# A change to a kernel

A Trainium2 kernel in raw Bass. Each change is traced through the code before it is run; then its result is given, and at the end why.

## The inputs

From the reference program:

~~~python
D_MODEL = 1024
BATCH = 1
SEQ = 256
DEPTH = 2
GRID_W = 64
CTX_LEN = 256
D_MIX = D_MODEL
GROUP_W = D_MIX // 4
GLA_HEADS = 4
GLA_DV = GROUP_W // GLA_HEADS
GLA_DK = GLA_DV // 2
GLA_QK_W = GLA_HEADS * GLA_DK
GLA_GATE_RANK = 16
GLA_GATE_NORM = 16.0
GLA_CHUNK = 64
CONF_WIDTH = 31
SC_WIDTH = 3
POOL_WINDOWS = (2, 4, 8, 16)
POOL_GROUPS = 4
POOL_GW = GROUP_W // POOL_GROUPS
N_GROUPS = 4
EXPERTS_PER_GROUP = 8
N_EXPERTS = N_GROUPS * EXPERTS_PER_GROUP
TOP_K_INNER = 2
D_EXPERT = D_MODEL // 2
MOE_BLOCK = 256
NORM_EPS = 1e-6
IN_SPLITS = (GLA_QK_W, GLA_QK_W, GROUP_W, GROUP_W, GLA_GATE_RANK, GLA_GATE_RANK,
             2 * GROUP_W, GROUP_W, GROUP_W, GROUP_W, GROUP_W)
N_IN = 2 * GLA_QK_W + 2 * GLA_GATE_RANK + 8 * GROUP_W
kernel_name = 'hybrid_parallel_group_flow_block'
_drawn_inputs = setup_inputs
def setup_inputs(seed: int = 0) -> dict:
    key = jax.random.key(seed)
    keys = iter(jax.random.split(key, 32))
    def rnd(shape, scale):
        return jax.random.normal(next(keys), shape, jnp.float32) * scale
    L, D = DEPTH, D_MODEL
    return {
        'x': rnd((BATCH, SEQ, D), 1.0),
        'c': rnd((BATCH, D), 1.0),
        'ctx': rnd((BATCH, CTX_LEN, D), 1.0),
        'c_ctx': rnd((D,), 1.0),
        'w_mod': rnd((L, D, 6 * D), 0.5 * D ** -0.5),
        'b_mod': rnd((L, 6 * D), 0.02),
        'g_norm1': 1.0 + rnd((L, D), 0.05),
        'g_norm2': 1.0 + rnd((L, D), 0.05),
        'w_in': rnd((L, D, N_IN), D ** -0.5),
        'gla_w_gate_f': rnd((L, GLA_GATE_RANK, GLA_QK_W), GLA_GATE_RANK ** -0.5),
        'gla_b_gate_f': rnd((L, GLA_QK_W), 0.1),
        'gla_w_gate_b': rnd((L, GLA_GATE_RANK, GLA_QK_W), GLA_GATE_RANK ** -0.5),
        'gla_b_gate_b': rnd((L, GLA_QK_W), 0.1),
        'gla_g_out': 1.0 + rnd((L, GROUP_W), 0.05),
        'conf_w_dw': rnd((L, CONF_WIDTH, GROUP_W), CONF_WIDTH ** -0.5),
        'conf_b_dw': rnd((L, GROUP_W), 0.02),
        'conf_ln_g': 1.0 + rnd((L, GROUP_W), 0.05),
        'conf_ln_b': rnd((L, GROUP_W), 0.02),
        'sc_w_dw': rnd((L, SC_WIDTH, GROUP_W), SC_WIDTH ** -0.5),
        'pool_w': rnd((L, POOL_GROUPS, POOL_GW, POOL_GW), POOL_GW ** -0.5),
        'pool_scale': 1.0 + rnd((L, GROUP_W), 0.1),
        'w_out': rnd((L, D_MIX, D), D_MIX ** -0.5),
        'router_w_group': rnd((L, D, N_GROUPS), D ** -0.5),
        'router_b_group': rnd((L, N_GROUPS), 0.01),
        'router_w_expert': rnd((L, D, N_EXPERTS), D ** -0.5),
        'router_b_expert': rnd((L, N_EXPERTS), 0.01),
        'expert_w_in': rnd((L, N_EXPERTS, D, 2 * D_EXPERT), D ** -0.5),
        'expert_w_out': rnd((L, N_EXPERTS, D_EXPERT, D), D_EXPERT ** -0.5),
        'g_final': 1.0 + rnd((D,), 0.05),
    }
def setup_inputs(seed=0):
    import zlib
    import numpy as np
    out = dict(_drawn_inputs(seed))
    spreads = {}
    factors = {'c_ctx': 2.983,
     'gla_w_gate_f': 2.752,
     'gla_b_gate_f': 5.475,
     'gla_w_gate_b': 3.403,
     'gla_b_gate_b': 8.0,
     'gla_g_out': 5.184,
     'conf_b_dw': 5.134,
     'conf_ln_g': 5.796,
     'conf_ln_b': 21.34,
     'router_b_group': 14.404,
     'router_b_expert': 21.91,
     'pool_scale': 3.177}
    for name, (base, spread) in spreads.items():
        noise = np.random.default_rng([zlib.crc32(name.encode()), seed]).standard_normal(out[name].shape)
        drawn = base * np.exp(spread * noise) if base else spread * noise
        out[name] = jnp.asarray(drawn.astype(out[name].dtype))
    for name, factor in factors.items():
        out[name] = (out[name] * factor).astype(out[name].dtype)
    return out
~~~

## The kernel

This version passes the check below. Parts that the changes do not touch are left out, as marked.

~~~python
import numpy as np
from contextlib import ExitStack
import concourse.bass as bass
from concourse import mybir
ALU = mybir.AluOpType
ACT = mybir.ActivationFunctionType
F32 = mybir.dt.float32
BF16 = mybir.dt.bfloat16
I32 = mybir.dt.int32
U32 = mybir.dt.uint32
AX_X = mybir.AxisListType.X
P = 128
D = 1024
KT = D // P
DEPTH = 2
SEQ = 256
CTX = 256
XT_TILES = SEQ // P
TILES = (SEQ + CTX) // P
GRID_W = 64
ROWS = SEQ // GRID_W
GROUP_W = D // 4
HEADS = 4
# ... lines 24 to 27 left out
GATE_NORM = 16.0
# ... lines 29 to 33 left out
N_IN = 2 * QK_W + 2 * RANK + 8 * GROUP_W
NG = 4
# ... lines 36 to 41 left out
QTR = D // 4
# ... lines 43 to 45 left out
V_CB, V_LG, V_LB, V_SC, V_PS = CONF_K, CONF_K + 1, CONF_K + 2, CONF_K + 3, CONF_K + 3 + SC_K
# ... lines 47 to 51 left out
PADW = 8
PX = GRID_W + 2 * PADW
POOL_X = ROWS * PX
POOL_N = POOL_X + CTX + 2 * PADW
def in_chunks(name, a):
# ... lines 57 to 60 left out
    if name == "w_in":
        rows = a.reshape(DEPTH, KT, P, N_IN).transpose(0, 2, 1, 3)
        return np.concatenate([rows[:, :, :, u:v].reshape(DEPTH, -1) for u, v in WIN], axis=1)
# ... lines 64 to 67 left out
    return a
def layer_tiles(l):
    return XT_TILES if l == DEPTH - 1 else TILES
# ... lines 71 to 77 stand in the diff
                    ("inv", 2 * POOL_N)):
        CONST_COLS[name] = (at, n)
# ... lines 80 to 86 stand in the diff
    c = np.zeros((P, CONST_N), np.float32)
    def put(name, v):
        a, n = CONST_COLS[name]
# ... lines 90 to 92 left out
    put("ident", j == i)
    put("ones", 1.0)
    put("before", j < i)
# ... lines 96 to 99 left out
    put("sel", (j % 32) == np.arange(2)[None, :])
# ... lines 101 to 115 left out
    key = np.tile(np.arange(P, dtype=np.float32)[:, None], (1, DEPTH))
# ... lines 117 to 126 left out
    inv = np.zeros((P, 2, POOL_N), np.float32)
# ... lines 128 to 164 left out
def scan_jobs(l, opened):
    readers = {"mod": "A", "next": "A", "o": "AD", "ty": "A", "out": "D", "pre": "D"}
    jobs = []
    for name, *args in gla_steps(l):
# ... lines 169 to 176 left out
        elif name == "pre" and opened:
            jobs.append((("out", *args), "D"))
        elif name != "pre" and not (name == "out" and opened):
            jobs.append(((name, *args), readers[name]))
    return jobs
def psum_jobs(l, opened=False):
    nt = layer_tiles(l)
    jobs = []
    norms = [(("norm", 0, k), "AD"[k % 2]) for k in range(KT)]
# ... lines 186 to 193 stand in the diff
    jobs += [(("vec",), "D")]
    jobs += [(("scb", 0), "A"), (("scb", 1), "A"), (("scc", 0), "A"), (("scc", 1), "A")]
    jobs += [(("scx", 0), "D"), (("scx", 1), "D"), (("pool", 0), "A"), (("pool", 1), "A")]
    jobs += [(("z",), "A")]
    jobs += [(("zw", 0), "AD"), (("zw", 1), "AD"), (("mean",), "D")]
    jobs += [(("g", t), "A") for t in range(nt)]
    jobs += [(("var",), "A")]
    jobs += [(("mod", 4), "A"), (("mod", 5), "A")]
    jobs += [(("cum", i), "A") for i in range(4)] + [(("dec",), "A")] + turned_jobs("modT", 2)
    jobs += [(("qkv", 0), "A"), (("pm", 0), "D"), (("pm", 1), "D"), (("qkv", 1), "A")]
    jobs += [(("mod", 6), "A"), (("mod", 7), "A"), (("qkv", 2), "A")] + turned_jobs("modT", 3) + [(("qkv", 3), "A")]
    jobs += [(("mod", 8), "A"), (("mod", 9), "A")]
    jobs += [(("tq", 0), "A"), (("tk", 0), "A")] + turned_jobs("modT", 4) + [(("tq", 1), "A"), (("tk", 1), "A")]
# ... lines 207 to 234 left out
        for key in order:
# ... lines 236 to 272 left out
def build(nc, t_in, out):
    ctx = ExitStack()
    with ctx:
        def sb(name, shape, dt=F32):
            return ctx.enter_context(nc.sbuf_tensor(name, shape, dt))
        def sem(name):
            return ctx.enter_context(nc.semaphore(name))
        SLOT = 4 * D
        ring = sb("ring", [P, 6 * SLOT])
        X = sb("resid", [P, TILES, D])
# ... lines 283 to 295 left out
        cst = sb("cst", [P, TAIL + TAIL_N])
# ... lines 297 to 301 left out
        modv = sb("modv", [P, 2, 2, 2, KT])
# ... lines 303 to 314 left out
        banks = ctx.enter_context(nc.psum_tensor("bank", [P, 8, 512], F32))
# ... lines 316 to 324 left out
        def bc(ap, axis, n):
            v = ap.unsqueeze(axis)
            shape = list(v.shape)
            shape[axis] = n
            return v.broadcast_to(shape)
        ident = const("ident")
        ones = const("ones")
# ... lines 332 to 342 left out
        aT = actT[:, :].rearrange("p (k t) -> p k t", k=KT)
# ... lines 344 to 365 left out
        sel = work[:, 1536:2048]
# ... lines 367 to 408 left out
        oneh = work[:, 4096:5120].rearrange("p (n s) -> p n s", s=P)
        rows2 = work[:, 5120:6144].rearrange("p (n w b) -> p n w b", w=2, b=MAX_BLOCKS)
        made, read_a, read_d = sem("made"), sem("read_a"), sem("read_d")
# ... lines 412 to 418 stand in the diff
        s_bg = sem("first_bias_gain_rows_loaded")
        s_quarter = sem("quarter_of_first_modulation_ready")
        s_even, s_odd = sem("even_chunks_modulated"), sem("odd_chunks_modulated")
# ... lines 422 to 463 left out
        b_gath = [[sem(f"b_gathered{l}_{b}") for b in range(2)] for l in range(DEPTH)]
# ... lines 465 to 472 left out
        jobs = PsumJobs([j for l in range(DEPTH) for j in psum_jobs(l)])
        jobs.lay_out([k for l in range(DEPTH) for k, _ in psum_jobs(l, opened=True)])
        chunks = Ring()
# ... lines 476 to 483 left out
        def take(eng, l, *key):
            i = jobs.at[(l,) + key]
            eng.wait_ge(made, i + 1)
            return PS[jobs.where[(l,) + key]]
        def done(ins, who, l, *key):
            i = jobs.at[(l,) + key]
            jobs.taken[who].append(i)
            assert jobs.taken[who] == sorted(jobs.taken[who]) and jobs.upto[i][who] == len(jobs.taken[who]), key
            return ins.then_inc(read_a if who == "A" else read_d, 1)
        def got(eng, who, l, *key):
            eng.wait_ge(read_a if who == "A" else read_d, jobs.upto[jobs.at[(l,) + key]][who])
# ... lines 495 to 510 left out
        def slot_view(key):
            s, _ = chunks.where[key]
# ... lines 513 to 523 left out
        def route(dve, link, tt, ts, stt, quarter, first_tokens, l, nt):
# ... lines 525 to 566 left out
            ts(key_rows, const("ident", NE)[:, 0:NE], order_key[0:NE, :], None, ALU.mult).then_inc(s_key, 1)
# ... lines 568 to 577 left out
            ts(slots_ahead, place_of[:, 0:NE], place_of[:, NE:NE + 1], float(BLK), ALU.is_gt, ALU.mult).then_inc(s_nb, 1)
# ... lines 579 to 623 left out
                done(dve.tensor_copy(xtab[0:1, 0:3 * PLACES + 1], bank[0:1, 0:3 * PLACES + 1]), "D", l, "lists")
# ... lines 625 to 627 left out
                done(dve.tensor_copy(xrow[0:1, 0:3 * PLACES + 2], bank[0:1, 0:3 * PLACES + 2]), "D", l, "lists")
# ... lines 629 to 645 left out
            ts(gtab[:, 0:MAX_BLOCKS], f0, const("qrow"), None, ALU.add).then_inc(s_tab, 1)
# ... lines 647 to 664 left out
        def load_modulation(eng, l):
            b = t_in["b_mod"][l].rearrange("(i p k) -> p i k", p=P, k=KT)
            eng.dma_start(bmod[:, :, :], b).then_inc(s_mpar[l], 16)
            eng.dma_start(gnorm[:, :], t_in["g_norm2"][l].rearrange("(p k) -> p k", k=KT)).then_inc(s_mpar[l], 16)
        def load_params(eng, l):
# ... lines 670 to 686 left out
            for g in range(4):
                h = 64 * (g % 2)
                ld(poolw[h:h + 64, g // 2, h:h + 64], t_in["pool_w"][l, g])
            ld(wrt[:, :, 0:NE], t_in["router_w_expert"][l].rearrange("(p k) n -> p k n", k=KT))
            ld(wrt[:, :, NE:], t_in["router_w_group"][l].rearrange("(p k) n -> p k n", k=KT))
            for g in (0, 64):
                ld(rbias[g:g + NE, :], t_in["router_b_expert"][l:l + 1, :].rearrange("o n -> n o"))
                ld(rbias[g + NE:g + NE + NG, :], t_in["router_b_group"][l:l + 1, :].rearrange("o n -> n o"))
            assert n == N_PAR, n
        xg_clear = []
        block = ctx.enter_context(nc.Block())
        @block.sync
        def _(sp):
# ... lines 700 to 706 stand in the diff
                    if c == 2:
                        src = ewout[e + NE * l:e + NE * l + 1, :, 2 * h:2 * h + 2, :].rearrange("o p k n -> (o p) k n")
                    else:
                        src = ewin[e + NE * l:e + NE * l + 1, c, :, 2 * D * h:2 * D * (h + 1)]
                        src = src.rearrange("o p (k n) -> (o p) k n", k=2)
                    sp.dma_start(halves(s)[h], src).then_inc(slot_ready[s], 16)
                for local, key in enumerate(stream(l)):
                    s, _ = chunks.where[key]
                    n = key[2]
                    if local >= (2 if l else 6):
                        sp.wait_ge(slot_ready[chunks.where[stream(l)[local - 2]][0]],
                                   chunks.where[stream(l)[local - 2]][1])
                    if local >= 4:
                        before = max(i for i in range(local) if stream_slots(l)[i] == s)
                        sp.wait_ge(made, jobs.at[last_use(stream(l)[before])] + 1)
                    elif l:
                        if local == 0:
                            of_29 = blocks_before(sp, NE - 2)
                            of_30 = blocks_before(sp, NE - 1)
                        if s == 2:
                            sp.wait_ge(b_out[l - 1], of_29 + 0)
                        else:
                            sp.wait_ge(b_hid[l - 1], (of_29 if s < 2 else of_30) + 0)
                        sp.sem_inc(s_paced, 1)
                    dst = slot_view(key)
                    if key[1] == "mod":
# ... lines 733 to 735 left out
                    else:
                        src = wout[l, n].rearrange("p (k n) -> p k n", k=4)
                    if key == (0, "win", 0):
# ... lines 739 to 744 stand in the diff
                        e, c = [k for k, v in HELD[l].items() if v == 9][0]
                        held_src = ewin[e + NE * l:e + NE * l + 1, c, :, :].rearrange("o p n -> (o p) n")
                        sp.dma_start(held[:, :], held_src).then_inc(slot_ready[9], 16)
                        if l:
                            sp.wait_ge(s_xn, norm_base(l, 0) + TILES)
                            half_chunk(10, 0)
                    if key == (0, "mod", 1):
                        dst, src = first_win
                        sp.dma_start(dst[:, 4:, :], src[:, 4:, :]).then_inc(s_win0, 16)
                def expert_chunk(e, c, s):
# ... lines 755 to 760 left out
                    sp.dma_start(dst, src).then_inc(slot_ready[s], 16)
# ... lines 762 to 765 left out
                for e, c in ahead:
                    s = expert_slot(e, c)
                    key = [k for k in stream(l) if chunks.where[k][0] == s][-1] if s < 4 else None
                    if s == 5 or key == (l, "wout", 0):
                        sp.wait_ge(s_pre, l + 1)
                    elif s < 4:
                        sp.wait_ge(made, jobs.at[last_use(key)] + 1)
                    elif s == 4:
                        sp.wait_ge(made, jobs.at[(l, "o", LAYER_T[l] - 1)] + 1)
                    elif s == 8:
                        sp.wait_ge(made, jobs.at[(l, "htok", LAYER_T[l] - 1, 1)] + 1)
                    elif s == 6:
                        sp.wait_ge(s_hd, 16 * sum(LAYER_T[:l + 1]))
                        sp.wait_ge(made, jobs.at[(l, "first", 1)] + 1)
                    else:
                        sp.wait_ge(made, jobs.at[(l, "tables")] + 1)
                        sp.wait_ge(s_tab, l + 1)
                    expert_chunk(e, c, s)
                    if l + 1 == DEPTH and s == 8:
                        sp.wait_ge(s_res, sum(LAYER_T))
# ... lines 786 to 789 left out
                def refill(at, j):
# ... lines 791 to 793 left out
                    for c in range(3):
                        if isinstance(at, int) and (at, c) in HELD[l]:
                            continue
                        sp.wait_ge((b_scA, b_hid, b_out)[c][l], gone + 0)
                        sp.sem_inc(s_paced, 1)
                        expert_chunk(e, c, chunk_slot(l, j, c))
                sp.wait_ge(s_xt, l + 1)
# ... lines 801 to 806 left out
                else:
# ... lines 808 to 812 left out
                    sp.dma_start(gfin, t_in["g_final"].rearrange("(o d) -> o d", o=1).broadcast_to([P, D])).then_inc(s_gf, 16)
            for t in range(XT_TILES):
                sp.wait_ge(s_fin, t + 1)
                sp.dma_start(out[0, t * P:(t + 1) * P, :], X[:, t, :]).then_inc(s_out, 16)
            sp.wait_ge(s_out, 16 * XT_TILES)
        @block.gpsimd
        def _(pool):
# ... lines 820 to 828 left out
            for l in range(DEPTH):
# ... lines 830 to 837 left out
                def load_gates():
                    pool.wait_ge(s_gs, 16 * (2 * l + 1))
                    row = 4 * l
                    pool.dma_start(gates[:, 0:vs, :], bc(gd[row:row + vs, :], 0, P)).then_inc(s_gb, 16)
                def load_expert_gates():
                    pool.wait_ge(s_gs, 16 * (2 * l + 2))
                    row = 4 * l + 2
                    for g in range(4):
                        pool.dma_start(egate[BLK * g:BLK * (g + 1), 0:vs, :],
                                       bc(gd[row:row + vs, QTR * g:QTR * (g + 1)], 0, BLK)).then_inc(s_eg5, 16)
# ... lines 848 to 850 left out
                pool.memset(S0, 0.0).then_inc(s_setup, 1)
                if l == 0:
                    s, landed = chunks.where[(0, "mod", 1)]
# ... lines 854 to 866 stand in the diff
                    if m == 1:
                        link(pool.tensor_tensor(a[:, 4:n - 3], b[:, 2:n - 5], b[:, 6:n - 1], ALU.add))
                        link(pool.tensor_tensor(b[:, 8:n - 7], a[:, 4:n - 11], a[:, 12:n - 3], ALU.add))
                    for q in range(2 if nt == TILES else 1):
                        for h, s in ((0, a), (1, b)):
                            ph = slice(64 * h, 64 * h + 64)
# ... lines 873 to 876 left out
                            link(pool.tensor_tensor(mid(s), mid(s), mid(inv), ALU.mult))
# ... lines 878 to 902 left out
                pool.memset(sel, 0.0).then_inc(b_sel[l], 1)
# ... lines 904 to 948 left out
        def _(act):
            steps = [0]
            def link(ins):
                steps[0] += 1
                ins.then_inc(s_act, 1)
# ... lines 954 to 960 stand in the diff
                              t_in["b_mod"][l, 0:2 * D].rearrange("(r p) -> r p", p=P)).then_inc(s_bg, 16)
                act.dma_start(bg_rows[r + 2 * KT:r + 3 * KT, :],
                              t_in["g_norm1"][l].rearrange("(r p) -> r p", p=P)).then_inc(s_bg, 16)
# ... lines 964 to 967 left out
            act.wait_ge(s_cst, 16)
            act.activation(warm, const("eps"), ACT.Sqrt)
            load_modulation(act, 0)
            def mod_rows(l, n):
                bank = take(act, l, "mod", n)
                rows = msb[:, :].rearrange("p (k q) -> p k q", k=KT)[:, :, 64 * (n % 2):64 * (n % 2 + 1)]
                done(copy(rows, bank[:, :].rearrange("p (q k) -> p k q", k=KT)), "A", l, "mod", n)
            def quarter_rows(l, q, name):
                half = slice(512 * (q % 2), 512 * (q % 2 + 1))
                done(copy(msb[:, half], take(act, l, name, q)), "A", l, name, q)
            def root_of_squares(l, n, t):
# ... lines 979 to 981 left out
                    act.wait_ge(s_comb, sum(LAYER_T[:l - 1]) + t + 1)
                    act.wait_ge(s_gend, l)
                scratch = xn[:, t, :] if n else work[:, 4096 + 1024 * (t % 2):5120 + 1024 * (t % 2)]
# ... lines 985 to 991 stand in the diff
            def second_norm(l, t):
                root_of_squares(l, 1, t)
                act.wait_ge(s_rstd, norm_base(l, 1) + t + 1)
                act.activation(xn[:, t, :], X[:, t, :], ACT.Copy, scale=rstd[:, t:t + 1]).then_inc(s_xn, 1)
            def modulate(l):
                for k in range(0, KT, 2):
                    bank = take(act, l, "norm", 0, k)
                    for v in range(2):
                        ins = act.activation(aT[:, k, 256 * v:256 * v + 256], bank[:, 256 * v:256 * v + 256],
                                             ACT.Identity, bias=modv[:, 0, 0, v, k:k + 1],
                                             scale=modv[:, 0, 1, v, k:k + 1])
                    done(ins, "A", l, "norm", 0, k)
            def modulate_half(l, half):
# ... lines 1005 to 1007 left out
                for j in range(0, KT // 2, 2):
                    bank = take(act, l, "norm", 1, half, j)
                    for i in range(2):
                        k = 2 * j + i
                        ins = act.activation(aT[:, k, W * half:W * (half + 1)], bank[:, W * i:W * (i + 1)], ACT.Identity,
                                             bias=modv[:, 1, 0, v, k:k + 1], scale=modv[:, 1, 1, v, k:k + 1])
                    done(ins, "A", l, "norm", 1, half, j)
            for l in range(DEPTH):
                nt = LAYER_T[l]
                N = nt * P
                vs = 2 if l < DEPTH - 1 else 1
# ... lines 1019 to 1040 stand in the diff
                    bank = take(act, l, "cgate", m)
                    done(copy(sg[:, m, 0:N], bank[:, 0:N], ACT.Sigmoid), "A", l, "cgate", m)
                for m in range(2):
                    bank = take(act, l, "scb", m)
                    done(copy(scb[:, m, 0:N], bank[:, 0:N]), "A", l, "scb", m)
                for m in range(2):
                    bank = take(act, l, "scc", m)
                    done(copy(scc[:, m, 0:N], bank[:, 0:N]), "A", l, "scc", m)
                act.wait_ge(s_setup, 4 + 2 * (l + 1))
                for m in range(2):
                    bank = take(act, l, "pool", m)
                    ins = copy(pin[:, m, 0:POOL_X].rearrange("p (r w) -> p r w", r=ROWS)[:, :, PADW:PADW + GRID_W],
# ... lines 1053 to 1068 left out
                copy(flat, flat, ACT.Ln, bias=1.0).then_inc(s_lab, 1)
                got(act, "D", l, "mean")
                copy(sg[:, :, 0:N], glu[:, :, 0:N], ACT.Square).then_inc(s_sq, 1)
# ... lines 1072 to 1078 left out
                for i, outs in enumerate((((0, 1.0), (1, -1.0)), ((2, 1.0),), ((3, 1.0), (4, -1.0)), ((5, 1.0),))):
                    bank = take(act, l, "cum", i)
                    for j, s in outs:
                        ins = copy(ex[:, j, :, :].rearrange("p t c -> p (t c)"), bank[:, :], ACT.Exp,
                                   scale=s / GATE_NORM)
# ... lines 1084 to 1087 left out
                for t in range(TILES):
# ... lines 1089 to 1094 left out
                    if t == 0:
                        act.wait_ge(s_un, l + 1)
                        for m in range(2):
                            copy(glu[:, m, 0:N], glu[:, m, 0:N], ACT.Silu, bias=chv[:, m, V_LB:V_LB + 1],
                                 scale=chv[:, m, V_LG:V_LG + 1]).then_inc(s_yc, 1)
# ... lines 1100 to 1108 left out
                def squares(t):
# ... lines 1110 to 1116 left out
                    copy(so, so, ACT.Sqrt, bias=const("eps"), scale=1.0 / DV).then_inc(s_ro, 1)
# ... lines 1118 to 1127 left out
                for g in range(2):
                    rows = slice(64 * g, 64 * g + NE + NG)
                    ins = copy(lgT[0:NE + NG, 0:N].rearrange("p (u g i) -> p g u i", g=2, i=P)[:, g, :, :],
                               bank[rows, 0:N // 2].rearrange("p (u i) -> p u i", i=P), ACT.Identity,
                               bias=rbias[rows, :])
# ... lines 1133 to 1141 left out
                copy(r4[1][:, 0:nt, :], r4[0][:, 0:nt, :], ACT.Exp).then_inc(s_eg, 1)
                act.wait_ge(s_ddh, 2 * l + 2)
                copy(rr[3][:, 0:nt], rr[2][:, 0:nt], ACT.Exp).then_inc(s_eg, 1)
# ... lines 1145 to 1147 left out
                for b in range(2):
                    bank = take(act, l, "first", b)
                    copy(xg[:, b, :], bank[:, 0:QTR]).then_inc(s_xg, 1)
                act.wait_ge(s_xt, l + 1)
                count = blocks_in_all(act)
                act.activation(warm, const("eps"), ACT.Silu)
                with act.Fori(0, count) as k:
                    act.wait_ge(b_hid[l], k + 1)
                    copy(raw, PS[1][:, 0:256]).then_inc(b_raw[l], 1)
                    act.wait_ge(b_t2[l], k + 1)
# ... lines 1158 to 1164 stand in the diff
            tr = pe.transpose
            freed = {"A": 0, "D": 0}
            def clear(l, *key):
                p = jobs.last[(l,) + key]
                if p >= 0:
                    for c in jobs.readers[p]:
                        if jobs.upto[p][c] > freed[c]:
                            freed[c] = jobs.upto[p][c]
                            pe.wait_ge(read_a if c == "A" else read_d, freed[c])
                return PS[jobs.where[(l,) + key]]
            def open_(l, *key):
                i = jobs.at[(l,) + key]
                assert i == jobs.next, (key, jobs.keys[jobs.next])
                jobs.next += 1
                return clear(l, *key)
# ... lines 1180 to 1183 left out
            pe.wait_ge(s_cst, 16)
            pe.wait_ge(s_bg, 64)
            bank = open_(0, "bg")
            tr(bank[:, 0:3 * KT * DEPTH], bg_rows, ident[0:3 * KT * DEPTH, 0:3 * KT * DEPTH]).then_inc(made, 1)
            pe.wait_ge(s_csil, 2)
            def mod_product(l, n, name="mod"):
                w = chunk(l + (name == "next"), "mod", n)
                bank = open_(l, name, n)
                for k in range(KT):
                    g = 32 * (k % 4)
                    ins = mm(bank[g:g + 32, :], csil[:, k, :], w[:, k, :], start=k < 4, stop=k >= 4)
                ins.then_inc(made, 1)
# ... lines 1196 to 1230 left out
            def router_half(l, half):
                per = LAYER_T[l] // 2
                bank = PS[jobs.where[(l, "router")]]
                for k in range(KT):
                    got(pe, "AD"[k // 2 % 2], l, "norm", 1, half, k // 2)
                    for t in range(per * half, per * (half + 1)):
                        g, u = 64 * (t % 2), P * (t // 2)
                        ins = mm(bank[g:g + NE + NG, u:u + P], wrt[:, k, :], aT[:, k, t * P:(t + 1) * P], start=k == 0,
                                 stop=k == KT - 1, skip_group_check=True)
                return ins
            for l in range(DEPTH):
                nt = LAYER_T[l]
                N = nt * P
                def quarter_T(q):
                    got(pe, "A", 0, "mod", q)
                    bank = open_(0, "modT", q)
                    for j in range(4):
                        a = 512 * (q % 2) + j * P
                        ins = tr(bank[:, j * P:(j + 1) * P], msb[:, a:a + P], ident)
                    ins.then_inc(made, 1)
                if l == 0:
# ... lines 1252 to 1279 stand in the diff
                    bank = open_(l, *key)
                    for k in range(KT):
                        if key == ("cgate", 0):
                            got(pe, "AD"[k % 2], l, "norm", 0, k)
                        ins = mm(bank[:, 0:N], w[:, k, m * P:(m + 1) * P], aT[:, k, 0:N], start=k == 0,
# ... lines 1285 to 1287 left out
                if l == 0:
                    gated = [(2, ("cgate", 0)), (0, ("ca", 0)), (3, ("cgate", 1)), (1, ("ca", 1))]
                    for a, key in gated[1:]:
                        clear(0, *key)
                    for q in range(4):
                        if q == 2:
                            pe.wait_ge(s_win0, 16)
                        for i, (a, key) in enumerate(gated):
# ... lines 1296 to 1302 stand in the diff
                                ins.then_inc(made, 1)
                            elif i == 1:
                                mod_product(0, q + 1)
                            elif i == 2:
                                quarter_T(q + 1)
                else:
                    for m in range(2):
                        channels(w, 2 + m, "cgate", m)
                        channels(w, m, "ca", m)
                pe.wait_ge(s_par[l], 16 * N_PAR)
                bank = open_(l, "vec")
                for m in range(2):
                    ins = tr(bank[:, VEC_ROWS * m:VEC_ROWS * (m + 1)], vecs[0:VEC_ROWS, m * P:(m + 1) * P],
                             ident[0:VEC_ROWS, 0:VEC_ROWS])
# ... lines 1317 to 1326 left out
                bank = open_(l, "z")
                for k in range(KT):
                    for t in range(TILES):
                        ins = mm(bank[2 * RANK * t:2 * RANK * (t + 1), 0:P], w[:, k, 256:288],
                                 aT[:, k, t * P:(t + 1) * P], start=k == 0, stop=k == KT - 1)
                ins.then_inc(made, 1)
                got(pe, "A", l, "z")
                for i in range(2):
                    bank = open_(l, "zw", i)
                    for t in range(2):
                        a = (2 * i + t) * P
                        ins = mm(bank[:, 256 * t:256 * t + 256], zT[0:2 * RANK + 1, a:a + P],
# ... lines 1339 to 1344 stand in the diff
                ins.then_inc(made, 1)
                for t in range(nt):
                    bank = open_(l, "g", t)
                    for k in range(KT):
                        ins = mm(bank[:, 0:256], aT[:, k, t * P:(t + 1) * P], w[:, k, 0:256], start=k == 0,
# ... lines 1350 to 1352 left out
                bank = open_(l, "var")
                for m in range(2):
                    ins = mm(bank[:, 0:N], ones, sg[:, m, 0:N], start=m == 0, stop=m == 1)
                ins.then_inc(made, 1)
                mod_product(l, 4)
                mod_product(l, 5)
# ... lines 1359 to 1371 left out
                for t in range(TILES):
# ... lines 1373 to 1386 left out
                    for m in range(2):
                        bank = open_(l, "pm", m)
                        rows = pin[:, m, 0:POOL_X].rearrange("p (r w) -> p r w", r=ROWS)[:, :, PADW:PADW + GRID_W]
# ... lines 1390 to 1500 left out
                mm(bank[0:NE, 0:NE], const("ones", NE)[:, 0:NE], key_rows, start=True, stop=True).then_inc(made, 1)
# ... lines 1502 to 1504 left out
                mm(bank[0:NE, NE:NE + 1], sooner, const("ones", NE)[:, 0:1], start=True, stop=True).then_inc(made, 1)
# ... lines 1506 to 1511 left out
                mm(bank[:, 0:nt * NE].rearrange("p (t e) -> p t e", t=nt), nbrep[0:NE, :],
                   bc(slots_ahead, 1, nt), start=False, stop=True, skip_group_check=True).then_inc(made, 1)
# ... lines 1514 to 1644 left out
        def _(dve):
# ... lines 1646 to 1653 left out
            ts = dve.tensor_scalar
# ... lines 1655 to 1664 left out
            def quarter(l, q, at, *key):
                half = mt[:, :, 4 * (q % 2):4 * (q % 2) + 4]
                rows = take(dve, at, *key)[:, :].rearrange("p (j g c) -> p c j g", j=4, g=4)[:, 0:2, :, :]
                ins = dve.tensor_reduce(half, rows, AX_X, ALU.add)
                if "D" in jobs.readers[jobs.at[(at,) + key]]:
                    done(ins, "D", at, *key)
                    got(dve, "D", at, *key)
                else:
                    link(ins)
                ks = slice(2 * q, 2 * q + 2)
                link(tt(modv[:, 0, :, :, ks], half.rearrange("p v (i k) -> p i v k", i=2),
                        bc(first_bg[:, l, 0:2, ks], 2, 2), ALU.add))
                stt(modv[:, 0, 1, :, ks], modv[:, 0, 1, :, ks], 1.0, bc(first_bg[:, l, 2, ks], 1, 2), ALU.add,
                    ALU.mult).then_inc(s_quarter, 1)
                dve.wait_ge(s_quarter, 4 * l + q + 1)
            def shift_scale(l, i):
                for h in range(2):
                    bank = take(dve, l, "modT", i, h)
                    rows = bank[:, :].rearrange("p (k g c) -> p c k g", k=4, g=4)[:, 0:2, :, :]
                    done(dve.tensor_reduce(mt[:, :, 4 * h:4 * h + 4], rows, AX_X, ALU.add), "D", l, "modT", i, h)
# ... lines 1685 to 1714 left out
            def taps(dst, src, m, row, width, both, bias):
                c = width // 2
                def part(kind):
# ... lines 1718 to 1752 left out
            for l in range(DEPTH):
# ... lines 1754 to 1757 left out
                if l == 0:
                    bank = take(dve, 0, "bg")
                    done(dve.tensor_copy(first_bg[:, :, :, :].rearrange("p l r k -> p (l r k)"),
# ... lines 1761 to 1783 stand in the diff
                for m in range(2):
                    bank = take(dve, l, "ca", m)
                    got(dve, "A", l, "cgate", m)
# ... lines 1787 to 1845 left out
                heads = const("heads")
# ... lines 1847 to 1874 left out
                def rows(t):
# ... lines 1876 to 1944 left out
                for t in range(nt):
# ... lines 1946 to 1948 left out
                    part = banks[:, a:a + 4, QTR * (t % XT_TILES):QTR * (t % XT_TILES + 1)]
                    v = X[:, t, :].rearrange("p (g n) -> p g n", g=4)
                    tt(v, part, v, ALU.add).then_inc(s_comb, 1)
            for t in range(XT_TILES):
                invert_rms(DEPTH, 0, t)
            dve.wait_ge(s_rstd, norm_base(DEPTH, 0) + XT_TILES)
            dve.wait_ge(s_gf, 16)
            for t in range(XT_TILES):
                stt(X[:, t, :], X[:, t, :], rstd[:, t:t + 1], gfin, ALU.mult, ALU.mult).then_inc(s_fin, 1)
# ... lines 1958 to 1961 left out
def kernel(**inputs):
# ... lines 1963 to 1968 left out
    for name in _INS:
        a = _np.ascontiguousarray(in_chunks(name, _np.asarray(inputs[name])))
        arrays[f"in_{name}"] = a
        args[name] = nc.dram_tensor(f"in_{name}", a.shape, _mybir.dt.from_np(a.dtype), kind="ExternalInput").ap()
    arrays["in_consts"] = constants()
    args["consts"] = nc.dram_tensor("in_consts", (P, CONST_N), F32, kind="ExternalInput").ap()
# ... lines 1975 to 1978 left out
~~~

## The check

Each version is built for the chip and then run in the instruction-level simulator with its race detector on. The run must end, and the outputs must be finite and agree with the reference within bounds. A version can fail by a data race, a semaphore race, a deadlock, NaN or inf, wrong values, a read of memory that it has not written, or a refusal by the build. The simulator fills memory that was never written with NaN and refuses most reads of bytes that still belong to an earlier tile. The race detector takes semaphore waits and drains, with what follows from them, as order. Queue order serves between TensorE's matmuls and transposes, except in the row-tile case below; on another engine it does not order a compute instruction's write after an earlier compute instruction's read, whatever the distance. It also counts as data races, when nothing orders them, two engines on one PSUM bank and 32-partition quadrant, reads included; two matmuls from different row tiles of one tiling mode into one bank and quadrant; and two Pool instructions in which different Q7 cores both read or both write the same 16 partitions, the cores being counted from each operand's start partition. A wait on an engine's compute instruction covers its earlier compute instructions. Most reads of SBUF or PSUM bytes last written under another tensor's name are refused, padding included.

## Change 1, to the kernel above

~~~diff
--- before.py
+++ after.py
@@ -71,7 +71,7 @@
 CONST_COLS = {}
 def _const_layout():
     at = 0
-    for name, n in (("ident", P), ("ones", P), ("before", P), ("sel", 2), ("heads", HEADS), ("pair", 2), ("eps", 1), ("chunks", 2),
+    for name, n in (("ident", P), ("eps", 1), ("ones", P), ("before", P), ("sel", 2), ("heads", HEADS), ("pair", 2), ("chunks", 2),
                     ("tok1", TILES), ("qrow", 1), ("rev4", NG), ("rev32", NE), ("thr", 2 * 16), ("expert", 1),
                     ("slot", P), ("block", MAX_BLOCKS), ("key", DEPTH),
                     ("shift", DEPTH * (NE + 1)), ("cum_f", P), ("cum_b", P), ("after", P), ("prev", P),
@@ -80,7 +80,7 @@
         at += n
     return at
 CONST_N = _const_layout()
-INV = CONST_COLS["inv"][0]
+REST = CONST_COLS["ones"][0]
 TAIL = CONST_COLS["cum_f"][0]
 TAIL_N = 2 * D
 def constants():
@@ -186,8 +186,7 @@
     gated = [(("cgate", 0), "A"), (("ca", 0), "D"), (("cgate", 1), "A"), (("ca", 1), "D")]
     if l == 0:
         quarters = [[(("mod", q), "A"), (("modT", q), "D")] for q in range(4)]
-        jobs += [(("bg",), "D")] + norms[0:KT - 1] * opened + quarters[0][0:1] + norms[0:KT - 1] * (not opened)
-        jobs += quarters[0][1:] + norms[KT - 1:] + gated * opened
+        jobs += [(("bg",), "D")] + quarters[0] + norms + gated * opened
         jobs += quarters[1] + quarters[2] + quarters[3] + gated * (not opened)
     else:
         jobs += norms + gated
@@ -412,7 +411,7 @@
         slot_ready = [sem(f"slot_ready{s}") for s in range(10)] + [sem("slot_in_parts_ready"), sem("second_slot_in_parts_ready")]
         s_c = sem("conditions_loaded")
         s_cst = sem("constants_loaded")
-        s_inv = sem("window_counts_loaded")
+        s_rest = sem("other_constants_loaded")
         s_in = [sem("x_loaded"), sem("ctx_loaded")]
         s_mpar = [sem(f"modulation_params_loaded{l}") for l in range(DEPTH)]
         s_par = [sem(f"params_loaded{l}") for l in range(DEPTH)]
@@ -700,7 +699,6 @@
             sp.dma_start(craw[:, 0, :], t_in["c"][0].rearrange("(p k) -> p k", k=KT)).then_inc(s_c, 16)
             sp.dma_start(craw[:, 1, :], t_in["c_ctx"].rearrange("(p k) -> p k", k=KT)).then_inc(s_c, 16)
             sp.dma_start(X[:, 0:XT_TILES, :], t_in["x"][0].rearrange("(t p) d -> p t d", p=P)).then_inc(s_in[0], 16)
-            sp.dma_start(X[:, XT_TILES:, :], t_in["ctx"][0].rearrange("(t p) d -> p t d", p=P)).then_inc(s_in[1], 16)
             for l in range(DEPTH):
                 def half_chunk(s, h):
                     e, c = [k for k, v in HELD[l].items() if v == s][0]
@@ -739,6 +737,8 @@
                         first_win = dst, src
                         dst, src = dst[:, 0:4, :], src[:, 0:4, :]
                     sp.dma_start(dst, src).then_inc(slot_ready[s], 16)
+                    if key == (0, "mod", 0):
+                        sp.dma_start(X[:, XT_TILES:, :], t_in["ctx"][0].rearrange("(t p) d -> p t d", p=P)).then_inc(s_in[1], 16)
                     if key == (l, "win", 3):
                         if l:
                             sp.wait_ge(made, jobs.at[(l, "vec")] + 1)
@@ -854,13 +854,13 @@
                     pool.wait_ge(slot_ready[s], landed)
                     pool.wait_ge(s_setup, 6)
                     load_params(pool, 0)
-                    pool.dma_start(cst[:, INV:CONST_N], t_in["consts"][:, INV:]).then_inc(s_inv, 16)
+                    pool.dma_start(cst[:, REST:CONST_N], t_in["consts"][:, REST:]).then_inc(s_rest, 16)
                 n = POOL_N if nt == TILES else POOL_X
                 for m in range(2):
                     got(pool, "A", l, "pool", m)
                     a, b, src = pA, pB, pin[:, m, :]
                     if l == m == 0:
-                        pool.wait_ge(s_inv, 16)
+                        pool.wait_ge(s_rest, 16)
                     inv = const("inv").rearrange("p (m n) -> p m n", m=2)[:, m, :]
                     link(pool.tensor_tensor(a[:, 1:n], src[:, 0:n - 1], src[:, 1:n], ALU.add))
                     link(pool.tensor_tensor(b[:, 2:n - 1], a[:, 1:n - 2], a[:, 3:n], ALU.add))
@@ -954,7 +954,7 @@
                 act.wait_ge(s_act, steps[0])
             def copy(o, i, func=ACT.Copy, **kw):
                 return act.activation(o, i, func, **kw)
-            act.dma_start(cst[:, 0:INV], t_in["consts"][:, 0:INV]).then_inc(s_cst, 16)
+            act.dma_start(cst[:, 0:REST], t_in["consts"][:, 0:REST]).then_inc(s_cst, 16)
             for l in range(DEPTH):
                 r = 3 * KT * l
                 act.dma_start(bg_rows[r:r + 2 * KT, :],
@@ -985,7 +985,7 @@
                 link(act.activation(scratch, X[:, t, :], ACT.Square, accum_out=ss[:, t:t + 1]))
                 copy(rstd[:, t:t + 1], ss[:, t:t + 1], ACT.Sqrt, bias=const("eps"), scale=1.0 / D).then_inc(s_ss, 1)
             def norm(l, tiles):
-                for t in range(tiles):
+                for t in tiles:
                     if l == 0 and t % XT_TILES == 0:
                         act.wait_ge(s_in[t // XT_TILES], 16)
                     root_of_squares(l, 0, t)
@@ -1019,22 +1019,28 @@
                 n_y = sum(LAYER_T[:l])
                 if l == 0:
                     act.wait_ge(s_cst, 16)
-                norm(l, TILES)
-                if l == 0:
+                    norm(0, range(XT_TILES))
                     quarter_rows(0, 0, "mod")
-                    for k in range(0, KT, 2):
-                        done(copy(aT[:, k, :], take(act, 0, "norm", 0, k)), "A", 0, "norm", 0, k)
+                    norm(0, range(XT_TILES, TILES))
                     for q in range(4):
+                        k = 2 * q
                         if q:
                             quarter_rows(0, q, "mod")
-                        got(act, "A", 0, "norm", 0, 2 * q)
+                            got(act, "A", 0, "norm", 0, k)
                         act.wait_ge(s_quarter, q + 1)
+                        rows = aT[:, k, :] if q else take(act, 0, "norm", 0, 0)
                         for v in range(2):
-                            part = aT[:, 2 * q, 256 * v:256 * v + 256]
-                            ins = copy(part, part, ACT.Identity, bias=modv[:, 0, 0, v, 2 * q:2 * q + 1],
-                                       scale=modv[:, 0, 1, v, 2 * q:2 * q + 1])
-                        ins.then_inc(s_even, 1)
+                            c = slice(256 * v, 256 * v + 256)
+                            ins = copy(aT[:, k, c], rows[:, c], ACT.Identity, bias=modv[:, 0, 0, v, k:k + 1],
+                                       scale=modv[:, 0, 1, v, k:k + 1])
+                        if q:
+                            ins.then_inc(s_even, 1)
+                        else:
+                            done(ins, "A", 0, "norm", 0, 0)
+                            for k in range(2, KT, 2):
+                                done(copy(aT[:, k, :], take(act, 0, "norm", 0, k)), "A", 0, "norm", 0, k)
                 else:
+                    norm(l, range(TILES))
                     act.wait_ge(s_quarter, 8)
                     modulate(l)
                 for m in range(2):
@@ -1158,7 +1164,7 @@
                     gate_T = PS[2][:, 0:256].rearrange("p (i n) -> p i n", i=2)[:, :, 0:2 * BLK]
                     copy(sil, gate_T, ACT.Silu).then_inc(b_sil[l], 1)
                 act.activation(warm, const("eps"), ACT.Sqrt)
-            norm(DEPTH, XT_TILES)
+            norm(DEPTH, range(XT_TILES))
         @block.tensor
         def _(pe):
             mm = pe.matmul
@@ -1252,28 +1258,28 @@
                     def turned(t, k):
                         return tr(PS[jobs.where[(0, "norm", 0, k)]][:, t * P:(t + 1) * P], xn[:, t, k * P:(k + 1) * P],
                                   ident)
+                    def fill(bank):
+                        for _ in range(3):
+                            mm(bank[:, :].rearrange("p (a n) -> p a n", a=4), ident, bc(ident, 1, 4), start=True, stop=True)
+                    fill(clear(0, "mod", 0))
+                    mod_product(0, 0)
                     for t in range(TILES):
                         pe.wait_ge(s_xn, t + 1)
-                        if t == TILES - 1:
-                            bank = clear(0, "mod", 0)
-                            for _ in range(3):
-                                mm(bank[:, :], ident, cst[:, 0:512], start=True, stop=True)
-                            mod_product(0, 0)
-                        for k in range(KT - 1):
+                        if t == XT_TILES:
+                            quarter_T(0)
+                            fill(clear(0, "norm", 0, KT - 2))
+                        for k in range(KT - 2):
                             if t == 0:
                                 clear(0, "norm", 0, k)
                             ins = turned(t, k)
                             if t == TILES - 1:
                                 in_order(0, "norm", 0, k)
                                 ins.then_inc(made, 1)
-                    quarter_T(0)
-                    open_(0, "norm", 0, KT - 1)
-                    for t in range(TILES):
-                        ins = turned(t, KT - 1)
-                    ins.then_inc(made, 1)
-                    bank = clear(0, "cgate", 0)
-                    for _ in range(3):
-                        mm(bank[:, :], ident, cst[:, 0:512], start=True, stop=True)
+                    for k in (KT - 2, KT - 1):
+                        open_(0, "norm", 0, k)
+                        for t in range(TILES):
+                            ins = turned(t, k)
+                        ins.then_inc(made, 1)
                 else:
                     norm_T(l)
                 def channels(w, m, *key):
@@ -1296,7 +1302,10 @@
                             if q == 3:
                                 in_order(0, *key)
                             for k in (2 * q, 2 * q + 1):
-                                pe.wait_ge(s_odd if k % 2 else s_even, q + 1)
+                                if q:
+                                    pe.wait_ge(s_odd if k % 2 else s_even, q)
+                                else:
+                                    got(pe, "AD"[k], 0, "norm", 0, k)
                                 ins = mm(PS[jobs.where[(0,) + key]][:, :], w[:, k, a * P:(a + 1) * P], aT[:, k, :],
                                          start=k == 0, stop=k == KT - 1, skip_group_check=True)
                             if q == 3:
@@ -1339,6 +1348,8 @@
                                  wgate[0:2 * RANK + 1, :], start=True, stop=True)
                     ins.then_inc(made, 1)
                 pe.wait_ge(s_u, l + 1)
+                if l == 0:
+                    pe.wait_ge(s_rest, 16)
                 bank = open_(l, "mean")
                 for m in range(2):
                     ins = mm(bank[:, 0:N], ones, u[:, m, 0:N], start=m == 0, stop=m == 1)
@@ -1761,23 +1772,27 @@
                                          bank[:, 0:3 * KT * DEPTH]), "D", 0, "bg")
                     got(dve, "D", 0, "bg")
                 for t in range(TILES):
+                    if l == 0 and t == XT_TILES:
+                        quarter(0, 0, 0, "modT", 0)
                     invert_rms(l, 0, t)
                     dve.wait_ge(s_rstd, norm_base(l, 0) + t + 1)
                     ts(xn[:, t, :], X[:, t, :], rstd[:, t:t + 1], None, ALU.mult).then_inc(s_xn, 1)
                 if l == 0:
-                    def plain(k):
-                        done(dve.tensor_copy(aT[:, k, :], take(dve, 0, "norm", 0, k)), "D", 0, "norm", 0, k)
-                    for k in (1, 3, 5):
-                        plain(k)
                     for q in range(4):
-                        quarter(0, q, 0, "modT", q)
+                        if q:
+                            quarter(0, q, 0, "modT", q)
+                        k = 2 * q + 1
+                        rows = aT[:, k, :] if q else take(dve, 0, "norm", 0, 1)
                         for v in range(2):
-                            k = 2 * q + 1
-                            part = aT[:, k, 256 * v:256 * v + 256]
-                            ins = ts(part, part, modv[:, 0, 1, v, k:k + 1], modv[:, 0, 0, v, k:k + 1], ALU.mult, ALU.add)
-                        ins.then_inc(s_odd, 1)
-                        if q == 0:
-                            plain(KT - 1)
+                            c = slice(256 * v, 256 * v + 256)
+                            ins = ts(aT[:, k, c], rows[:, c], modv[:, 0, 1, v, k:k + 1], modv[:, 0, 0, v, k:k + 1],
+                                     ALU.mult, ALU.add)
+                        if q:
+                            ins.then_inc(s_odd, 1)
+                        else:
+                            done(ins, "D", 0, "norm", 0, 1)
+                            for k in range(3, KT, 2):
+                                done(dve.tensor_copy(aT[:, k, :], take(dve, 0, "norm", 0, k)), "D", 0, "norm", 0, k)
                 else:
                     dve.wait_ge(s_quarter, 8)
                     modulate(l)
~~~

### Trace

1. The diff, hunk by hunk.
 - Constants: `eps` moves next to `ident`; `INV` becomes `REST`, the column where `ones` starts.
 - `psum_jobs`: layer 0 becomes bg, mod0, modT0, norm0..7, then the rest.
 - `s_inv` becomes `s_rest`.
 - Sync: the ctx load (`X[:, 2:4]`, `s_in[1]`) moves after the first half of `(0,"mod",0)`'s following load point.
 - Pool loads and waits for `REST:` instead of `INV:`.
 - ACT loads `0:REST`; `norm` takes a range; layer 0 interleaves norm(0,1), the mod0 copy, norm(2,3), then modulation. `s_even` is raised only for q>0.
 - PE: `fill` reads a broadcast ident; mod0 goes first; `quarter_T(0)` is at t == XT_TILES; six norm chunks interleave, and two come after. The waits on `s_even`/`s_odd` drop to q. `mean` waits `s_rest`.
 - DVE: `quarter(0, 0, 0, "modT", 0)` is at t == XT_TILES before `invert_rms`; chunk 1 is modulated straight from PSUM.

2. Constants. Does anything read a late column early? ACT reads `const("eps")`, and PE reads `ident` for bg, the fills, transposes and vec; both lie before REST and are covered by `s_cst` ≥ 16. `ones` is first used by PE in `mean`, behind `s_rest` ≥ 16. Pool's `inv` waits for `s_rest`. DVE receives `mean` through `made`, after PE's wait. The TAIL column is unchanged, since `eps` only moved in front of it. Some const users are in left-out lines, so those remain unverified.

3. Fill shapes. `bc(ident, 1, 4)` gives [128,4,128], and the output is [128,4,128] = 512 fp32, one bank. A source with step 0 is a read from SBUF on the moving side. Size is legal: the Trainium skill's PSUM page gives one bank, at most 512 columns, per matmul. This closes.

4. Job counts. `at`: bg 0, mod0 1, modT0 2, norm0..7 3..10, mod1 11. D readers in order: bg, modT0, norm1, 3, 5, 7, modT1. DVE's `done` calls follow the same order. A readers: mod0, norm0, 2, 4, 6, mod1; ACT calls `quarter_rows(0, 0, "mod")`, then norm0, norm2..6, then mod1. The assertion in `done` holds. PE opens bg, mod0, modT0, then norm0..5 through `in_order`, then norm6 and norm7, which matches `jobs.next`.

5. Is the bank of cgate0 cleared? The removed `bank = clear(0, "cgate", 0)` was its only clear, while `gated[1:]` skips it. The body of `lay_out` is left out. If the eight banks are taken in turn, bg is 0, mod0 1, modT0 2, norm0 3, ..., norm5 0, norm6 1, norm7 2, cgate0 3. The first cgate0 product then waits `got(pe, "A", 0, "norm", 0, 0)`, the read of that bank's last tenant. Under that layout the removal is covered; the printed lines do not prove the layout.

6. Counts on `s_even`/`s_odd`. Increments happen at q=1,2,3, giving 1,2,3; PE waits for q at q=1,2,3, and at q=0 uses `got` on norm0 and norm1. These match. In-place work on `aT[:, 2]` follows `got(act, "A", 0, "norm", 0, 2)`; on DVE, `quarter`'s `got` on modT1 covers the earlier copies of 3, 5 and 7.

7. ctx load. ACT waits `s_in[1]` at t=2, and sync issues that load after its first modulation load without any dependence on ACT. No cycle arises there.

8. PE against DVE over the norm loop. PE runs:
 `for t in range(TILES):` / `pe.wait_ge(s_xn, t + 1)` / `if t == XT_TILES:` / `quarter_T(0)`.
 DVE runs:
 `if l == 0 and t == XT_TILES:` / `quarter(0, 0, 0, "modT", 0)` / `invert_rms(l, 0, t)` ... `.then_inc(s_xn, 1)`.
 XT_TILES = 256/128 = 2 and TILES = 4.
 - t=0: DVE raises `s_xn` to 1; PE's wait for 1 passes, and it transposes six chunks.
 - t=1: `s_xn` becomes 2; PE passes its wait for 2. No `made` increment yet, because norm increments come only at t = 3.
 - t=2: which side moves first? DVE enters `quarter`, whose `take` does `eng.wait_ge(made, i + 1)` with i = 2, so it needs `made` ≥ 3. PE's first instruction of t=2 is `wait_ge(s_xn, 3)`, placed before `quarter_T(0)`.

9. Values at that point. `made` has 1 from bg and 1 from `mod_product(0, 0)`; the fills carry no increment. It stands at 2. The third increment is the last transpose of `quarter_T(0)`, behind PE's wait for `s_xn` ≥ 3. `s_xn` stands at 2; its third increment is DVE's `ts` for t=2, behind DVE's wait for `made` ≥ 3. Could ACT supply the missing `s_xn`? Its increment is in `second_norm`, which belongs after the mixer of layer 0, while ACT is held at norm0, which needs `s_quarter` ≥ 1 from the same `quarter`. ACT can compute its sums of squares for tiles 2 and 3 meanwhile, but that raises only `s_ss`.

10. Was this cycle absent before? Formerly DVE finished all four tiles before its first `quarter`, so PE's waits for 1 through 4 were met without modT0. The new code places the quarter ahead of tile 2 on DVE, while PE keeps its wait for tile 2 ahead of the transposes that feed that quarter. The two waits now face each other.

11. Weighing. The bank of cgate0 and unseen constant readers are only open points, mostly later in time. The cycle of step 9 stands on printed lines, is independent of timing and is met in the first norm. The forecast is that PE waits for `s_xn` 3 and DVE for `made` 3 for ever, with ACT and the rest stopping behind them.

Verdict before the run: it deadlocks (chance of passing: 3 in 100).

### Result

The version deadlocked.

~~~text
DeadlockException: Deadlock detected!
simulate(): machine quiescent with 8 timeline(s) still parked — deadlock:
  Core 0: DVE waits for PE, PE waits for ACT, ACT waits for DVE.
  The program has branches, so an instruction said to be still to come may never run.
  Core 0: DVE is stuck at I-5477 (TensorReduce, kernel.py:1679): made (Sem100) is 2 and must be >= 3. PE I-1778 (Matmult, kernel.py:1255) would add 1, but comes 4 instructions after I-1774, where PE is stuck; 236 more instructions would add to it.
  Core 0: PE is stuck at I-1774 (EventSemaphore, just before kernel.py:1255): normed (Sem143) is 2 and must be >= 3. ACT I-1425 (Activation, kernel.py:995) would add 1, but comes 93 instructions after I-1274, where ACT is stuck; 11 more instructions would add to it.
  Core 0: ACT is stuck at I-1274 (EventSemaphore, just before kernel.py:956): quarter_of_first_modulation_ready (Sem125) is 0 and must be >= 1. DVE I-5481 (TensorScalarPtr, kernel.py:1688) would add 1, but comes 2 instructions after I-5477, where DVE is stuck; 7 more instructions would add to it.
  Core 0: SP is stuck at I-64 (DMACopy, kernel.py:739): made (Sem100) is 2 and must be >= 14. PE I-1778 (Matmult, kernel.py:1255) would add 1, but comes 4 instructions after I-1774, where PE is stuck; 236 more instructions would add to it.
  Core 0: PL is stuck at I-865 (EventSemaphore, just before kernel.py:865): read_a (Sem101) is 1 and must be >= 15. ACT I-1276 (Activation, kernel.py:956) would add 1, but comes 2 instructions after I
~~~

## Trying a fix

Steps 8 to 10 found this fault: DVE's `take` of modT0 sees `made` at 2 of 3, PE sees `s_xn` at 2 of 3, and ACT waits for `s_quarter` 1. `quarter_T(0)` must precede PE's third `s_xn` wait; moving it there keeps DVE's early quarter.

~~~diff
--- before.py
+++ after.py
@@ -1265,8 +1265,8 @@
                     mod_product(0, 0)
                     for t in range(TILES):
-                        pe.wait_ge(s_xn, t + 1)
                         if t == XT_TILES:
                             quarter_T(0)
                             fill(clear(0, "norm", 0, KT - 2))
+                        pe.wait_ge(s_xn, t + 1)
                         for k in range(KT - 2):
                             if t == 0:
~~~

`quarter_T(0)` needs only ACT's copy of mod0, which follows the sums of squares of tiles 0 and 1. It raises `made` to 3, DVE finishes its quarter and raises `s_xn` to 3, and PE goes on. The job order stays the same. The fill now also precedes the wait; its `clear` needs an earlier tenant's read, likely mod0's. The unseen readers of late constants and the dropped clear of cgate0 remain the main risks. Chance of passing: 83 in 100.

The patched version passed the check.

The run confirms that the reordered wait removes the deadlock; it was not run on a chip. The patch cures the fault, adds no order and gives up no part of the change; that PE's fill now also precedes the wait for tile 2 was not tested alone. `quarter_T(0)` must precede that wait only while DVE's quarter stays ahead of its `ts` for tile 2; DVE's first quarter could instead follow that `ts`, one tile later, which was not tried. The forecast's tenant of the fill's bank is a guess at the left-out `lay_out`, marked as likely.

## Why change 1 failed

The deciding rule is in the code's waits: an engine may not wait for a result whose producer is waiting for that engine's later work. Before the change PE also called `quarter_T(0)` only after its whole norm loop, so neither engine handled modT0 between two tiles. A chip would hang too: the Trainium skill's page on debugging hangs lists an unsatisfiable set of semaphore waits as a cause.

The trace in hindsight. The forecast before the run was right, and steps 8 to 10 decided it. Two descriptions are wrong. Step 1 puts the ctx load after the "first half" of a following load point, but the diff issues it right after the DMA of `(0, "mod", 0)`; the load that is split is `(0, "win", 0)`. Step 7 places it correctly, and the forecast does not rest on it. Step 9 says that ACT's sums of squares raise only `s_ss`, but `link` also raises `s_act` there; none of the three waits in the cycle is on `s_act`.

Step 5 rested on a guessed layout, since `lay_out` is left out, and step 2 left constant readers in unseen lines open. Step 7 assumed that nothing holds sync before the first modulation load, while the stream order is left out. The failing run settles step 7's point, since ACT stands at its wait for `s_quarter`, which comes after its wait for `s_in[1]`; it does not settle the other two. The patched version passed the check and its repair touches none of them, so the simulator found no fault there.

To carry over. When a consumer's work is moved between two iterations of a loop shared by two engines, check that the producer's matching work does not sit behind a wait for what the consumer signals only after the moved work, counting both semaphores at that trip.
